# A change to a kernel

A Trainium2 kernel in raw Bass. Each change is traced through the code before it is run; then its result is given, and at the end why.

## The inputs

From the reference program:

~~~python
D_MODEL = 1024
BATCH = 1
SEQ = 256
DEPTH = 2
DEC_BATCH = 8
DEC_SEQ = 1
PAST_LEN = 2048
PAGE_SIZE = 128
D_CONV = D_MODEL
CONV_W = 3
N_HEADS = 4
D_MLSTM = 2 * D_MODEL
DV = D_MLSTM // N_HEADS
DK = DV // 2
D_QK = N_HEADS * DK
CHUNK = 64
D_FF = 2816
EPS = 1e-6
IN_SIZES = (D_CONV, D_CONV, D_CONV, D_QK, D_QK, D_MLSTM, D_MLSTM, N_HEADS, N_HEADS, D_MODEL, D_MODEL)
IN_COLS = 3 * D_CONV + 2 * D_QK + 2 * D_MLSTM + 2 * N_HEADS + 2 * D_MODEL
kernel_name = 'gated_conv_mlstm_macaron_step'
_drawn_inputs = setup_inputs
def setup_inputs(seed: int = 0) -> dict:
    key = jax.random.key(seed)
    ks = jax.random.split(key, 24)
    nrm = lambda k, shp, s: jax.random.normal(k, shp, jnp.float32) * s
    gain = lambda k, shp: 1.0 + 0.05 * jax.random.normal(k, shp, jnp.float32)
    return {
        'x_prompt': nrm(ks[0], (BATCH, SEQ, D_MODEL), 1.0),
        'x_sample': nrm(ks[1], (DEC_BATCH, DEC_SEQ, D_MODEL), 1.0),
        'state_conv': nrm(ks[2], (DEPTH, DEC_BATCH, CONV_W - 1, D_CONV), 1.0),
        'state_mlstm_c': nrm(ks[3], (DEPTH, DEC_BATCH, N_HEADS, DK, DV), 1.0),
        'state_mlstm_n': nrm(ks[4], (DEPTH, DEC_BATCH, N_HEADS, DK), 1.0),
        'state_mlstm_m': nrm(ks[5], (DEPTH, DEC_BATCH, N_HEADS), 1.0),
        'g_ffn1': gain(ks[6], (DEPTH, D_MODEL)),
        'w_ffn1_gu': nrm(ks[7], (DEPTH, D_MODEL, 2 * D_FF), D_MODEL ** -0.5),
        'w_ffn1_down': nrm(ks[8], (DEPTH, D_FF, D_MODEL), D_FF ** -0.5),
        'g_mix': gain(ks[9], (DEPTH, D_MODEL)),
        'w_in': nrm(ks[10], (DEPTH, D_MODEL, IN_COLS), D_MODEL ** -0.5),
        'w_conv': nrm(ks[11], (DEPTH, CONV_W, D_CONV), CONV_W ** -0.5),
        'b_igate': nrm(ks[12], (DEPTH, N_HEADS), 0.1),
        'b_fgate': jnp.linspace(3.0, 6.0, N_HEADS, dtype=jnp.float32) + nrm(ks[13], (DEPTH, N_HEADS), 0.1),
        'g_head': gain(ks[14], (DEPTH, D_MLSTM)),
        'w_proj_a': nrm(ks[15], (DEPTH, D_CONV, D_MODEL), D_CONV ** -0.5),
        'w_proj_b': nrm(ks[16], (DEPTH, D_MLSTM, D_MODEL), D_MLSTM ** -0.5),
        'w_out': nrm(ks[17], (DEPTH, D_MODEL, D_MODEL), D_MODEL ** -0.5),
        'g_ffn2': gain(ks[18], (DEPTH, D_MODEL)),
        'w_ffn2_gu': nrm(ks[19], (DEPTH, D_MODEL, 2 * D_FF), D_MODEL ** -0.5),
        'w_ffn2_down': nrm(ks[20], (DEPTH, D_FF, D_MODEL), D_FF ** -0.5),
        'g_final': gain(ks[21], (D_MODEL,)),
    }
def setup_inputs(seed=0):
    import zlib
    import numpy as np
    out = dict(_drawn_inputs(seed))
    spreads = {}
    factors = {'g_head': 2.923}
    for name, (base, spread) in spreads.items():
        noise = np.random.default_rng([zlib.crc32(name.encode()), seed]).standard_normal(out[name].shape)
        drawn = base * np.exp(spread * noise) if base else spread * noise
        out[name] = __import__('jax').numpy.asarray(drawn.astype(out[name].dtype))
    for name, factor in factors.items():
        out[name] = (out[name] * factor).astype(out[name].dtype)
    return out
~~~

## The kernel

This version passes the check below. Parts that the changes do not touch are left out, as marked.

~~~python
import concourse.bass as bass
from concourse import mybir
from contextlib import ExitStack
F32 = mybir.dt.float32
F32R = mybir.dt.float32r
ACT = mybir.ActivationFunctionType
ALU = mybir.AluOpType
P = 128
DEPTH = 2
D = 1024
NP, NS = 256, 8
T = NP + NS
H, DK, DV = 4, 256, 512
D_FF = 2816
EPS = 1e-6
KT = D // P
FT = D_FF // P
VT_TILES = H * DV // P
# ... lines 19 to 25 left out
FFN_PAIRS = D_FF // GW
# ... lines 27 to 29 left out
FFN_CHUNKS = C_DOWN + DOWN_CHUNKS * DOWN_GROUPS
FFN_GROUPS = 2 * FFN_PAIRS + DOWN_GROUPS
UNIT_GROUPS = D // GW
C_IN = FFN_CHUNKS
C_PA = C_IN + 11 * UNIT_GROUPS * 2
# ... lines 35 to 44 left out
assert CHUNKS % SLOTS == 0 and C_IN % SLOTS == 0 and GROUPS % 2 == 0 and G_IN % 2 == 0
M_TILE = 2 * VT_TILES
WG_TILE = 2 * FT
assert M_TILE + 2 * KT >= WG_TILE + 4
SCRATCH = 2048
AHEAD = 3
U_GB, U_GC, U_XA, U_Q, U_K, U_V, U_O = 0, 1, 2, 3, 4, 5, 7
ORDER_G = {name: G_IN + UNIT_GROUPS * n for n, name in enumerate(["q", "k", "v0", "v1", "gc", "xa", "gb", "o0", "o1", "ga", "gm"])}
PAR_FFN1, PAR_MIX, PAR_FFN2, PAR_CONV, PAR_HEAD, PARS = 0, 8, 16, 24, 48, 64
OP_NORM1, OP_NORM2, OP_YA, OP_MIX, OP_NORM3, OPS = 0, 8, 16, 24, 32, 40
SM_AW, SM_S, SM_N, SM_CV, SM_END = 0, 24, 120, 184, 312
NORMS = 3
def build_program(nc, x_prompt, x_sample, state_conv, state_c, state_n, state_m, g_ffn1, w_gu1, w_dn1,
                  g_mix, w_in, w_conv, b_i, b_f, g_head, w_pa, w_pb, w_out, g_ffn2, w_gu2, w_dn2, g_final,
                  y_prompt, y_sample, conv_p, c_p, n_p, m_p, conv_s, c_s, n_s, m_s):
    with ExitStack() as ctx:
# ... lines 61 to 64 left out
        X = sb("residual", [P, KT, T])
        A_h = sb("operand_hi", [P, KT, T], F32R)
        A_l = sb("operand_lo", [P, KT, T], F32R)
        wide = sb("wide_operand", [P, M_TILE + 2 * KT, T], F32R)
        G_h, G_l = wide[:, 0:FT, :], wide[:, FT:2 * FT, :]
        B_h, B_l = wide[:, 0:VT_TILES, :], wide[:, VT_TILES:2 * VT_TILES, :]
        M_h, M_l = wide[:, M_TILE:M_TILE + KT, :], wide[:, M_TILE + KT:M_TILE + 2 * KT, :]
        v_rows = wide[:, 2 * VT_TILES:2 * VT_TILES + 8, :].rearrange("p a t -> p (a t)")[:, 0:H * DV]
        QK = sb("q_k", [P, 2 * KT, T])
        GA, GM = QK[:, 0:KT, :], QK[:, KT:2 * KT, :]
# ... lines 75 to 77 left out
        U = sb("conv_input", [P, KT, T])
# ... lines 79 to 86 left out
        sq = sb("squares", [P, 2, T])
# ... lines 88 to 90 left out
        ident = sb("identity", [P, P])
# ... lines 92 to 95 left out
        par = sb("parameters", [P, DEPTH * PARS + KT])
        bias_i = sb("bias_i", [H, DEPTH])
        bias_f = sb("bias_f", [H, DEPTH])
        wg = sb("gate_weights", [P, KT, 2 * H])
        wg_h, wg_l = (wide[:, WG_TILE + 2 * i:WG_TILE + 2 * i + 2, :].rearrange("p a t -> p (a t)")[:, 0:KT * 36 + P - 36] for i in range(2))
# ... lines 101 to 114 left out
        u_keep = sb("conv_tail", [P, KT, 2 + NS])
# ... lines 116 to 119 left out
        ps = ctx.enter_context(nc.psum_tensor("psum", [P, 8, 512], F32))
        V_BANK, S_BANK, T_BANK = 4, 5, 6
# ... lines 122 to 145 left out
        cv_t = small[:, SM_CV:SM_END].rearrange("p (t b j) -> p t b j", t=KT, b=NS)
# ... lines 147 to 149 left out
        gf_rows = k_tok[0:KT, 1, 0:P]
        g_rows = QK[:, 0:4, :].rearrange("p a t -> p (a t)")[:, 0:D]
        y_banks = (T_BANK, 0, 2)
        y_rms = ps[:, S_BANK, 0:3]
# ... lines 154 to 156 left out
        num_s = ps[:, S_BANK, 0:P].rearrange("p (h v b) -> p h v b", h=H, v=VPH)
        den_s = ps[:, S_BANK, P:P + H * NS]
        n_rows_ps = ps[0:NS * H, S_BANK, 256:512]
        den_c = ps[:, S_BANK, 160:168].rearrange("p (st h) -> p st h", st=2)
        ms_c = ps[:, S_BANK, 168:176].rearrange("p (st h) -> p st h", st=2)
        np_ps = ps[:, S_BANK, 176:176 + H * KPH]
        npt_ps = ps[0:H * KPH, S_BANK, 256:256 + P]
        w_loaded = [sem(f"w_loaded{i}") for i in range(SLOTS)]
        split_hi = sem("split_hi")
# ... lines 166 to 173 left out
        small_loaded = sem("small_loaded")
        x_ready = sem("residual_ready")
# ... lines 176 to 187 left out
        wg_zero = sem("gate_weights_zero")
        wg_hi = sem("wg_hi")
        wg_ready = sem("wg_ready")
# ... lines 191 to 198 left out
        tr_free = [sem("tr_bank0_free"), sem("tr_bank1_free")]
# ... lines 200 to 203 left out
        n_out_ready = sem("n_out_ready")
# ... lines 205 to 243 left out
        SMALL_LOADS = 5
# ... lines 245 to 247 left out
        def own_step(eng):
            eng.sem_inc(passed, 1)
        def par_loads(eng, l0, l1):
            for i in range(l0, l1):
                for off, n, src in ((PAR_FFN1, 8, g_ffn1[i]), (PAR_MIX, 8, g_mix[i]), (PAR_FFN2, 8, g_ffn2[i]),
                                    (PAR_CONV, 24, w_conv[i].rearrange("j d -> (j d)")), (PAR_HEAD, 16, g_head[i])):
                    at = i * PARS + off
                    eng.dma_start(par_rows[at:at + n, :], src.rearrange("(t p) -> t p", p=P)).then_inc(prep_loaded, 16)
        @block.sync
        def _(sp):
            def load(l, c, slot, dst, src):
                sp.wait_ge(split_lo, l * CHUNKS + c + 1)
                own_step(sp)
                sp.dma_start(dst, src).then_inc(w_loaded[slot], 16)
# ... lines 262 to 277 left out
            def unit(l, c0, col):
                for j in range(8):
                    load(l, c0 + j, j % SLOTS, to(j % SLOTS), rows_of(w_in, l, CK * (j % 2), CK, col + GW * (j // 2)))
            par_loads(sp, 1, DEPTH)
            with sp.Fori(0, DEPTH) as l:
                ffn(l, 0, w_gu1, w_dn1)
                with sp.Fori(0, 4) as i:
                    unit(l, i * 8 + C_IN, i * D + U_Q * D)
                unit(l, C_IN + 32, U_GC * D)
                unit(l, C_IN + 40, U_XA * D)
                unit(l, C_IN + 48, U_GB * D)
                with sp.Fori(0, 2) as i:
                    unit(l, i * 8 + (C_IN + 56), i * D + U_O * D)
                with sp.Fori(0, 2) as i:
                    unit(l, i * 8 + (C_IN + 72), i * D + (GATE_COL + 2 * H))
# ... lines 293 to 305 left out
        def _(pool):
            pool.memset(ident[:, :], 0.0)
            pool.memset(causal[:, :], 0.0)
            pool.drain()
            pool.affine_select(out=ident[:, :], in_=ident[:, :], compare_op=ALU.not_equal, fill=1.0, base=0,
# ... lines 311 to 315 left out
            for s in (x_ready, chunk_done, *pair_free, *tr_free, *c_stored, *stage_stored, n_stored, m_stored, c_new, b_ready):
                pool.sem_inc(s, 1)
            with pool.Fori(0, DEPTH) as l:
                pool.wait_ge(chunk_done, 1 + l * CHUNKS)
                own_step(pool)
                pool.memset(wg_h.bitcast(F32), 0.0)
                pool.memset(wg_l.bitcast(F32), 0.0).then_inc(wg_zero, 1)
                pool.wait_ge(chunk_done, 1 + l * CHUNKS + C_IN)
                own_step(pool)
                pool.memset(v_rows[:, :].bitcast(F32), 0.0).then_inc(v_zero, 1)
# ... lines 326 to 333 left out
                own_step(pool)
# ... lines 335 to 340 left out
        def act_split(act, l, c, slot):
            act.wait_ge(w_loaded[slot], l * (16 * CHUNKS // SLOTS) + (c - slot) * 4 + 16)
            act.activation(hi[slot][:, :], raw[slot][:, :], ACT.Copy).then_inc(split_hi, 1)
        def dve_split(dve, l, c, slot):
# ... lines 345 to 350 stand in the diff
        def l1_states(i, j):
            return () if i < 1 or i > 11 else (0,) * (j == 0) if i == 1 else (1 + j,) if i == 2 else (i,) * (j == 0)
        @block.scalar
        def _(act):
            def ahead(l, c, j):
                act.wait_ge(chunk_done, 1 + l * CHUNKS + c)
                act_split(act, l, c + AHEAD, (j + AHEAD) % SLOTS)
# ... lines 358 to 366 left out
            norm_n = [0]
            def squares(l, q, ready=None):
                n = norm_n[0]
                norm_n[0] += 1
                if ready:
                    act.wait_ge(*ready)
                if q >= 2:
                    act.wait_ge(sums_ready, l * (3 * NORMS) + (n // 4 * 3 + q - 1))
                dst = sq if q else sq_sum
                act.activation(dst[:, :, :], X[:, 2 * q:2 * q + 2, :], ACT.Square).then_inc(sq_ready, 1)
            def operand_his(l, q, off):
                for f in range(2):
                    k = 2 * q + f
                    ins = act.activation(A_h[:, k, :], X[:, k, :], ACT.Copy, scale=par[:, bass.ds(l * PARS + (off + k), 1)])
                ins.then_inc(operand_hi, 1)
            def norm_root_of(l, n):
                act.wait_ge(norm_sum, l * NORMS + (n + 1))
                act.activation(rstd[:, :], ps[:, 7, 0:T], ACT.Sqrt, bias=eps[:, 0:1], scale=1.0 / D).then_inc(norm_root, 1)
            def ffn(l, which, c0, g0, norm, off):
                def pair_of(i, first):
                    for j in range(4):
                        ahead(l, i * 4 + (c0 + j), j)
                        if first and j == 0:
                            norm_root_of(l, norm)
# ... lines 391 to 394 left out
                    act.activation(G_h[:, bass.ds(i * 2, 2), :], val[:, :, :], ACT.Copy).then_inc(hidden_hi, 1)
# ... lines 396 to 398 left out
                for g in range(DOWN_GROUPS):
                    for j in range(DOWN_CHUNKS):
                        c = c0 + C_DOWN + g * DOWN_CHUNKS + j
                        if c + AHEAD < CHUNKS:
                            ahead(l, c, c)
                    if which == 0 or g < 3:
                        squares(l, g, (x_ready, 1 + l * 8 + (which * 4 + g + 1)))
                        operand_his(l, g, off)
            act.wait_ge(const_ready, 1)
            act.wait_ge(prep_tr, 2)
            for half in range(2):
                ins = act.activation(X[:, 4 * half:4 * half + 4, P:2 * P],
                                     ps[:, 2 + half, :].rearrange("p (k t) -> p k t", k=4), ACT.Copy)
# ... lines 412 to 414 left out
            for q in range(3):
                squares(0, q)
                if q == 0:
                    act.wait_ge(prep_copied, 4)
                operand_his(0, q, PAR_FFN1)
# ... lines 420 to 425 stand in the diff
                act.wait_ge(prep_tr, 4)
                act.dma_start(conv_rows, state_conv[bass.ds(l, 1)].rearrange("a b j d -> (a b j) d")).then_inc(small_loaded, 16)
# ... lines 428 to 445 stand in the diff
                        for j in range(2):
                            sample(g, j)
                            ahead(l, c0 + 2 * g + j, 2 * g + j)
# ... lines 449 to 461 stand in the diff
                        act.activation(s_rows[:, :, :], s_rows[:, :, :], ACT.Exp).then_inc(gate_exps, 1)
                        act.dma_start(m_p[bass.ds(l, 1), 0, :].rearrange("a h -> h a"), rows[:, 1, NP - 1:NP],
# ... lines 464 to 470 stand in the diff
                def scale_c(n, s, stores, b, h):
                    act.wait_ge(c_loaded[s], l * (16 * PER_SLOT[s]) + (stores * 16 + 16))
                    act.activation(C[s][:, :, :], C[s][:, :, :], ACT.Copy,
                                   scale=s_bc[:, bass.ds(h, 1), 0, b:b + 1].rearrange("p a c -> p (a c)")).then_inc(c_scaled, 1)
# ... lines 475 to 483 left out
                    return step, lambda g: store_c(i * 4 + (n0 + g), 2 + g, g, h)
                def token_copy(t):
                    act.wait_ge(tr_done, l * 16 + (t + 1))
                    act.activation(token_dst(t), ps[:, T_BANK + t % 2, :], ACT.Copy).then_inc(tr_free[t % 2], 1)
# ... lines 488 to 494 stand in the diff
                    act.activation(decay, decay, ACT.Exp).then_inc(decay_ready, 1)
                def head_square(h):
                    act.wait_ge(av_done, l * H + (h + 1))
                    both = ps[:, T_BANK:T_BANK + 2, :].rearrange("p a (b t) -> p (a b) t", b=2)
# ... lines 499 to 501 left out
                    act.activation(VH[:, VPH * h:VPH * h + VPH, 0:NP], both, ACT.Copy).then_inc(av_read, 1)
                def prompt_state(h):
                    for s in range(KPH):
                        act.wait_ge(cp_done, l * (2 * H) + (2 * h + s + 1))
                        act.activation(stage[:, s, :], ps[:, T_BANK + s, :], ACT.Copy).then_inc(cp_copied, 1)
# ... lines 507 to 530 left out
                unit(C_IN + 32, None, lambda g, j: l1_state(g, 1) if j else None, l1_last)
                unit(C_IN + 40, None, last=lambda g: l1_last(4 + g))
                unit(C_IN + 48, None, last=lambda g: l1_last(8 + g))
                act.wait_ge(n_out_ready, l1())
# ... lines 535 to 537 left out
                act.wait_ge(columns_read, l1())
                act.activation(head_ms[:, :, :], head_ms[:, :, :], ACT.Sqrt, bias=eps[:, 0:1], scale=1.0 / DV).then_inc(head_root, 1)
                act.wait_ge(tail_copied, l1())
# ... lines 541 to 549 left out
                for i in range(2):
                    unit(i * 8 + (C_IN + 56), lambda g: sigmoids(i, g, "o0", act_tmp[:, :, :]), *samples(i, 12))
                act.wait_ge(npt_copied, l1())
                act.dma_start(n_p[bass.ds(l, 1), 0].rearrange("a h (kt p) -> (a h kt) p", p=P), np_row).then_inc(n_stored, 16)
                with act.Fori(0, 2) as i:
                    unit(i * 8 + (C_IN + 72), lambda g: sigmoids(i, g, "ga", QK[:, bass.ds(i * 8 + 2 * g, 2), :]), *samples(i, 20))
# ... lines 556 to 561 left out
                act.wait_ge(hs_sum, l1())
# ... lines 563 to 566 left out
                for g in range(4):
                    for j in range(2):
                        ahead(l, C_WO + 2 * g + j, 2 * g + j)
                    squares(l, g, (pair_free[g % 2], 1 + l * (GROUPS // 2) + (G_WO // 2 + g // 2 + 1)))
                    operand_his(l, g, PAR_FFN2)
                ffn(l, 1, C_FFN2, G_FFN2, 2, PARS + PAR_FFN1)
            norm_n[0] = 3
            squares(DEPTH, 3, (x_ready, 1 + DEPTH * 8))
# ... lines 575 to 582 left out
            act.wait_ge(small_loaded, DEPTH * 16 * SMALL_LOADS)
# ... lines 584 to 590 left out
        def _(dve):
            TT, STT, TS = dve.tensor_tensor, dve.scalar_tensor_tensor, dve.tensor_scalar
            norm_n = [0]
            def ahead(l, c, j):
                dve_split(dve, l, c + AHEAD, (j + AHEAD) % SLOTS)
            def wait_group(l, c_end):
                dve.wait_ge(chunk_done, 1 + l * CHUNKS + c_end)
            def add_squares(l, q):
                n = norm_n[0]
                norm_n[0] += 1
# ... lines 601 to 605 left out
            def operand_los(l, q, off):
                dve.wait_ge(operand_hi, l * (4 * NORMS) + norm_n[0])
                for f in range(2):
                    k = 2 * q + f
                    ins = STT(A_l[:, k, :], X[:, k, :], par_at(l, off + k), A_h[:, k, :].bitcast(F32), ALU.mult, ALU.subtract)
# ... lines 611 to 617 left out
            def ffn(l, which, c0, g0, norm, off):
                def pair_of(i, first):
                    at = l * (2 * FFN_PAIRS) + (i + (which * FFN_PAIRS + 1))
# ... lines 621 to 628 left out
                    dve.wait_ge(gate_done, at)
                    TT(val[:, :, :], act_tmp[:, :, :], pair[1], ALU.mult).then_inc(pair_free[1], 1)
                    dve.wait_ge(hidden_hi, at)
                    TT(G_l[:, bass.ds(i * 2, 2), :], val[:, :, :], G_h[:, bass.ds(i * 2, 2), :].bitcast(F32),
                       ALU.subtract).then_inc(hidden_ready, 1)
# ... lines 634 to 636 left out
                for g in range(DOWN_GROUPS):
                    for j in range(DOWN_CHUNKS):
                        c = c0 + C_DOWN + g * DOWN_CHUNKS + j
                        if c + AHEAD < CHUNKS:
# ... lines 641 to 645 left out
                    STT(x, val[:, :, :], 0.5, x, ALU.mult, ALU.add).then_inc(x_ready, 1)
# ... lines 647 to 651 left out
            TT(pick[:, :], ident[:, 0:NS], ident[:, 32:32 + NS], ALU.add).then_inc(prep_copied, 1)
            for s in (0, 2):
                dve.wait_ge(prep_tr, s + 1)
                n = P if s < 2 else NS
                for half in range(2):
                    ins = dve.tensor_copy(X[:, 4 * half:4 * half + 4, s * P:s * P + n],
                                          ps[:, (0, 2, T_BANK)[s] + half, 0:4 * n].rearrange("p (k t) -> p k t", k=4))
                ins.then_inc(prep_copied, 1)
            dve.wait_ge(prep_tr, 4)
            dve.tensor_copy(par[:, :], ps[:, 4, 0:DEPTH * PARS + KT]).then_inc(prep_copied, 1)
            dve.wait_ge(block1_copied, 1)
            dve.drain()
            for q in range(3):
                add_squares(0, q)
                operand_los(0, q, PAR_FFN1)
            with dve.Fori(0, DEPTH) as l:
                def l1(c=0):
                    return l + (1 + c)
                dve_split(dve, l, 0, 0)
                norm_n[0] = 3
                add_squares(l, 3)
# ... lines 673 to 683 stand in the diff
                        for j in range(2):
                            sample(g, j)
                            ahead(l, c0 + 2 * g + j, 2 * g + j)
                        if evac:
                            wait_group(l, c0 + 2 * g + 2)
                            evac(g)
                        last(g)
                def scaled(dst):
                    def evac(g):
# ... lines 693 to 699 stand in the diff
                        dve.drain()
                        TS(gate_i, gate_i, bias_i[:, bass.ds(l, 1)], None, ALU.add)
                        TS(gate_f, gate_f, bias_f[:, bass.ds(l, 1)], None, ALU.add)
                        dve.drain()
                        TS(gate_mn, gate_f, 0.0, None, ALU.min)
                        dve.drain()
                        STT(gate_na, gate_mn, 2.0, gate_f, ALU.mult, ALU.subtract).then_inc(gate_exp_in, 1)
                    if g == 1:
                        dve.wait_ge(gate_log, l1())
                        TT(gate_lf, gate_mn, gate_ln, ALU.subtract)
                        dve.drain()
                        dve.tensor_tensor_scan(gate_b, ones[0:H, 0:1].broadcast_to([H, NP]), gate_lf[:, 0:NP], 0.0, ALU.mult, ALU.add)
                        dve.drain()
                        TT(aw[:, 0, :], gate_i[:, 0:NP], gate_b, ALU.subtract)
                        dve.drain()
                    if g == 2:
                        dve.tensor_tensor_scan(gate_mx, aw[:, 0, :], aw[:, 0, :], 0.0, ALU.max, ALU.max)
                        TT(s_inter, gate_lf[:, NP:T], m_old[:, :], ALU.add)
                        dve.drain()
                        dve.wait_ge(m_stored, 1 + l * 32)
                        TS(rows[:, 0, :], gate_mx, -1.0, None, ALU.mult)
                        TT(rows[:, 1, :], gate_b, gate_mx, ALU.add)
                        TT(m_new[:, :], s_inter, gate_i[:, NP:T], ALU.max)
                        dve.drain()
                        TT(s_rows[:, 0, :], s_inter, m_new[:, :], ALU.subtract)
                        TT(s_rows[:, 1, :], gate_i[:, NP:T], m_new[:, :], ALU.subtract)
                        TS(s_rows[:, 2, :], m_new[:, :], -1.0, None, ALU.mult).then_inc(gate_rows, 1)
                def norm_part(g, j):
                    if (g, j) == (0, 1):
# ... lines 729 to 736 stand in the diff
                for p in range(2):
                    dve.wait_ge(pair_free[p], 1 + l * (GROUPS // 2) + (ORDER_G["v0"] // 2))
                TS(q_s[:, :, :, :].rearrange("p h k b -> p (h k) b"), QK[:, 0:KT, NP:T], DK ** -0.5, None, ALU.mult)
                for kt in range(KPH):
                    TT(wk_s[:, :, kt, :], QK[:, KT + kt:2 * KT:KPH, NP:T], s_bc[:, :, 1, :], ALU.mult)
# ... lines 742 to 750 left out
                with dve.Fori(0, 2) as i:
                    unit(i * 8 + (C_IN + 16), scaled(lambda g: VH[:, bass.ds(i * 8 + 2 * g, 2), :]))
                def sample_state(n, s, b, h):
                    dve.wait_ge(c_scaled, l * (NS * H) + (n + 1))
                    dve.wait_ge(vbc_done, l * (NS * H) + (n + 1))
                    for kt in range(KPH):
                        w = wk_s[:, bass.ds(h, 1), kt, b:b + 1].rearrange("p a c -> p (a c)")
                        ins = STT(C[s][:, kt, :], ps[:, V_BANK, :], w, C[s][:, kt, :], ALU.mult, ALU.add)
# ... lines 759 to 763 left out
                        sample_state(n, n % 2, 4 + n // H, n % H)
                    if i >= 4 and i % 2 == 0 and j == 0:
                        head_score((i - 4) // 2)
# ... lines 767 to 773 stand in the diff
                    STT(decay[:, 0:NP], ps[:, T_BANK + 1, 0:NP], aw_t[:, 0, 0, h:h + 1], causal[:, :], ALU.add, ALU.min)
                    STT(decay[:, NP:NP + P], ps[:, T_BANK + 1, P:NP], aw_t[:, 0, 1, h:h + 1], causal[:, 0:P],
                        ALU.add, ALU.min).then_inc(decay_arg, 1)
                    for st in range(2):
                        kk = k_tok[:, st, h * DK:(h + 1) * DK]
                        TS(kk, kk, aw_t[:, 1, st, h:h + 1], None, ALU.mult)
                def head_score(h):
                    dve.wait_ge(decay_ready, l * H + (h + 1))
                    STT(score, ps[:, T_BANK, 0:NP + P], DK ** -0.5, decay, ALU.mult, ALU.mult).then_inc(score_ready, 1)
# ... lines 783 to 794 left out
                def head_diagonals():
                    dve.wait_ge(head_root, l1())
# ... lines 797 to 800 left out
                    for half in range(2):
                        for x in range(4):
                            ins = TS(diag[half][:, x, :], ident[:, :], head_f[:, x % 2, 2 * half + x // 2:2 * half + x // 2 + 1], None, ALU.mult)
                        ins.then_inc(diag_ready, 1)
                def sample_den():
                    dve.wait_ge(den_done, l1())
                    d = den_s.rearrange("p (h b) -> p h b", h=H)
                    TT(r_den[:, :, :], d, s_bc[:, :, 2, :], ALU.max)
                    dve.drain()
                    STT(r_den[:, :, :], d, -1.0, r_den[:, :, :], ALU.mult, ALU.max)
                    dve.drain()
                    dve.reciprocal(r_den[:, :, :], r_den[:, :, :])
                    dve.wait_ge(n_stored, 1 + l * (16 * (H + 1)))
                    dve.tensor_copy(n_out, n_rows_ps).then_inc(n_out_ready, 1)
                def l1_last(i):
                    if i == 0:
                        for t in range(4):
                            v_row_lo(t)
                        sample_den()
# ... lines 820 to 825 left out
                def gb_evac(g):
                    for f in range(2):
                        k = 2 * g + f
                        w = [par_at(l, PAR_CONV + KT * j + k) for j in range(3)]
                        TS(val[:, f, :], U[:, k, :], w[2], None, ALU.mult)
                    for j in (1, 0):
                        dve.drain()
                        for f in range(2):
                            k = 2 * g + f
                            w = par_at(l, PAR_CONV + KT * j + k)
# ... lines 836 to 846 left out
                unit(C_IN + 32, gc_evac, l1_state, l1_last)
                unit(C_IN + 40, xa_evac, lambda g, j: l1_state(4 + g, j), lambda g: l1_last(4 + g))
                unit(C_IN + 48, gb_evac, lambda g, j: l1_state(8 + g, j), lambda g: l1_last(8 + g))
# ... lines 850 to 853 left out
                dve.wait_ge(tail_done, l1())
                for s in range(2):
                    dve.wait_ge(stage_stored[s], 1 + l * (16 * STAGE_STORES) + 16 * H)
                dve.tensor_copy(stage[0:2 + NS, :, :], ps[0:2 + NS, T_BANK:T_BANK + 2, :]).then_inc(tail_copied, 1)
                head_diagonals()
                dve.wait_ge(n_read, l1())
                for i in range(2):
                    def o_evac(g):
                        tile = i * 8 + 2 * g
                        heads = VH[:, tile:tile + 2, 0:NP]
                        if tile == 0:
                            dve.wait_ge(npt_done, l1())
                            dve.tensor_copy(np_row, npt_ps).then_inc(npt_copied, 1)
                            dve.wait_ge(factors_done, l * 2 + 2)
                        TT(heads, heads, ps[:, T_BANK + i:T_BANK + i + 1, (g // 2) * NP:(g // 2 + 1) * NP].broadcast_to([P, 2, NP]), ALU.mult)
# ... lines 869 to 878 left out
                        TT(B_l[:, bass.ds(tile, 2), 0:NP], val[:, :, 0:NP], B_h[:, bass.ds(tile, 2), 0:NP].bitcast(F32),
                           ALU.subtract).then_inc(b_ready, 1)
                    unit(i * 8 + (C_IN + 56), o_evac, samples(i, 12))
                with dve.Fori(0, 2) as i:
                    unit(i * 8 + (C_IN + 72), scaled(lambda g: QK[:, bass.ds(i * 8 + 2 * g, 2), :]), samples(i, 20))
# ... lines 884 to 887 left out
                for q in range(4):
                    TT(A_l[:, 2 * q:2 * q + 2, :], U[:, 2 * q:2 * q + 2, :], A_h[:, 2 * q:2 * q + 2, :].bitcast(F32),
                       ALU.subtract).then_inc(operand_ready, 2)
# ... lines 891 to 894 left out
                own_step(dve)
# ... lines 896 to 912 left out
                dve.wait_ge(hs_root, l1())
# ... lines 914 to 923 left out
                TT(B_l[:, :, NP:T], hs_f, B_h[:, :, NP:T].bitcast(F32), ALU.subtract).then_inc(b_ready, 1)
                def mix(g, idx):
# ... lines 926 to 931 left out
                    TT(M_l[:, idx, :], val[:, :, :], M_h[:, idx, :].bitcast(F32), ALU.subtract).then_inc(operand_ready, 2)
# ... lines 933 to 944 left out
                ffn(l, 1, C_FFN2, G_FFN2, 2, PARS + PAR_FFN1)
            norm_n[0] = 3
# ... lines 947 to 952 left out
            for s in range(3):
                n = P if s < 2 else NS
                dve.wait_ge(y_tr, s + 1)
                for half in range(2):
                    cols = slice(half * 512, (half + 1) * 512)
                    STT(y_rows[0:n, s, cols], ps[0:n, y_banks[s] + half, :], y_scale[0:n, s:s + 1], g_rows[0:n, cols],
                        ALU.mult, ALU.mult).then_inc(y_copied, 1)
        @block.tensor
        def _(pe):
            def product(l, c, slot, n, out, src_h, src_l, k0, first, last, then=None):
# ... lines 963 to 965 left out
                for f in range(2):
                    cols = slice(f * P, (f + 1) * P)
                    for k in range(n):
                        a, z = first and k == 0, last and k == n - 1
                        pe.matmul(out[:, f, :], w_h[:, k, cols], src_h[:, k0 + k, :], start=a, stop=False)
                        pe.matmul(out[:, f, :], w_h[:, k, cols], src_l[:, k0 + k, :], start=False, stop=False)
                        ins = pe.matmul(out[:, f, :], w_l[:, k, cols], src_h[:, k0 + k, :], start=False, stop=z)
# ... lines 973 to 1006 left out
            for s in range(3):
                n = P if s < 2 else NS
                for k in range(KT):
                    src = x_rows[:, s, k * P:(k + 1) * P] if s < 2 else xs_rows[:, k * P:(k + 1) * P]
                    ins = pe.transpose(ps[:, (0, 2, T_BANK)[s] + k // 4, (k % 4) * n:(k % 4 + 1) * n], src, ident[0:n, 0:n])
                ins.then_inc(prep_tr, 1)
            pe.wait_ge(prep_loaded, 16 * PREP_LOADS)
            pe.transpose(ps[:, 4, 0:P], par_rows, ident[:, :])
            pe.transpose(ps[:, 4, P:P + KT], gf_rows, ident[0:KT, 0:KT]).then_inc(prep_tr, 1)
            pe.wait_ge(prep_copied, 4)
            pe.wait_ge(block1_copied, 1)
            pe.transpose(ps[0:KT, 4, 0:KT], gf_rows[:, 0:KT], ident[0:KT, 0:KT]).then_inc(num_done, 2)
            with pe.Fori(0, DEPTH) as l:
                def l1(c=0):
                    return l + (1 + c)
                ffn(l, 0, 0, 0, OP_NORM1, 0)
                def unit(c0, g0, before=lambda g, s: None, after=lambda g, s: None, end=lambda g: None):
                    for g in range(4):
                        for j in range(2):
                            before(g, j)
                            if j == 0:
                                group_free(l, g0 + g // 2, g % 2)
                            product(l, c0 + 2 * g + j, (2 * g + j) % SLOTS, CK, pair[g % 2], A_h, A_l, CK * j, j == 0, j == 1)
                            after(g, j)
                        end(g)
                unit(C_IN, G_IN // 2, lambda g, j: operand(l, OP_NORM2 + CK * (j + 1)) if g == 0 else None,
                     lambda g, j: norm_sums(l, 1) if (g, j) == (0, 0) else None)
                pe.wait_ge(wg_ready, l1())
                for k in range(KT):
                    cols = slice(36 * k, 36 * k + P)
                    o = ps[:, T_BANK, 0:T]
                    pe.matmul(o, wg_h[:, cols], A_h[:, k, :], start=k == 0, stop=False)
                    pe.matmul(o, wg_h[:, cols], A_l[:, k, :], start=False, stop=False)
                    ins = pe.matmul(o, wg_l[:, cols], A_h[:, k, :], start=False, stop=k == KT - 1)
                ins.then_inc(gates_done, 1)
                unit(C_IN + 8, ORDER_G["k"] // 2)
                pe.wait_ge(gate_exps, l1())
                pe.wait_ge(small_loaded, l * (16 * SMALL_LOADS) + 16 * SMALL_LOADS)
                own_step(pe)
                for kind in range(3):
                    for st in range(2):
                        at = SM_AW + kind * 8 + st * 4
                        pe.transpose(ps[:, T_BANK, at:at + H], aw[:, kind, st * P:(st + 1) * P], ident[0:H, 0:H])
                for h in range(H):
                    at = SM_S + 24 * h
                    pe.matmul(ps[:, T_BANK, at:at + 24], ident[0:H, h:h + 1].broadcast_to([H, P]),
                              s_rows[:, :, :], start=True, stop=True)
                for kt in range(KPH):
                    at = SM_N + 32 * kt
                    pe.transpose(ps[:, T_BANK, at:at + 32], n_old[:, kt * P:(kt + 1) * P], ident[0:NS * H, 0:NS * H])
                for k in range(KT):
                    at = SM_CV + 16 * k
                    ins = pe.transpose(ps[:, T_BANK, at:at + 16], conv_rows[:, k * P:(k + 1) * P], ident[0:2 * NS, 0:2 * NS])
                ins.then_inc(small_done, 1)
# ... lines 1061 to 1069 stand in the diff
                        elif t < 8:
                            src = QK[:, KT + (t // 2 - 2) * 4 + x, (t % 2) * P:(t % 2 + 1) * P]
# ... lines 1072 to 1078 stand in the diff
                        for p in range(2):
                            pe.wait_ge(tr_free[p], 1 + l * 8 + 8)
                    else:
                        pe.wait_ge(cp_copied, l * (2 * H) + 2 * h)
                    for st in range(2):
                        for kt in range(KPH):
                            pe.matmul(ps[:, T_BANK, st * NP:st * NP + NP - st * P],
                                      QK[:, KT + h * KPH + kt, st * P:(st + 1) * P],
                                      QK[:, h * KPH + kt, st * P:NP], start=kt == 0, stop=kt == KPH - 1)
                    pe.matmul(ps[:, T_BANK + 1, 0:NP], ident[0:H, h:h + 1].broadcast_to([H, P]),
                              rows[:, 0, :], start=True, stop=True).then_inc(score_done, 1)
                def values(h):
                    pe.wait_ge(score_ready, l * H + (h + 1))
                    for v in range(VPH):
                        out = ps[:, T_BANK + v // 2, (v % 2) * NP:(v % 2 + 1) * NP]
# ... lines 1094 to 1098 left out
                    for tt in range(2):
                        for st in range(tt + 1):
                            at = st * NP + (tt - st) * P
                            pe.matmul(den_c[:, tt, h:h + 1], score[:, at:at + P], ones[:, 0:1], start=st == 0, stop=st == tt)
                def head_columns(h):
                    pe.wait_ge(av_read, l * H + (h + 1))
                    for tt in range(2):
                        for v in range(VPH):
                            at = (v % 2) * NP + tt * P
                            ins = pe.matmul(ms_c[:, tt, h:h + 1], stage[:, v // 2, at:at + P], ones[:, 0:1],
                                            start=v == 0, stop=v == VPH - 1)
                    ins.then_inc(columns_done, 1)
                def prompt_state(h):
# ... lines 1112 to 1115 left out
                    for n in range(KPH * h, KPH * h + KPH):
                        for st in range(2):
                            ins = pe.matmul(ps[:, T_BANK + n % 2, :], k_tok[:, st, n * P:(n + 1) * P],
                                            v_tok[:, st, h * DV:(h + 1) * DV], start=st == 0, stop=st == 1)
                        ins.then_inc(cp_done, 1)
                def broadcast_v(n, b, h):
                    pe.wait_ge(c_new, 1 + l * (NS * H) + n)
                    pe.matmul(ps[:, V_BANK, :], pick[:, b:b + 1].broadcast_to([P, P]),
                              v_rows[:, bass.ds(h * DV, DV)], start=True, stop=True).then_inc(vbc_done, 1)
# ... lines 1125 to 1132 left out
                def sample_den():
                    pe.wait_ge(qn_ready, l1())
                    pe.matmul(den_s, ones[:, :], qn_sum[:, :, :], start=True, stop=True)
                    for kt in range(KPH):
                        ins = pe.transpose(n_rows_ps[:, kt * P:(kt + 1) * P], n_new[:, kt, :, :].rearrange("p h b -> p (h b)"), ident[:, :])
                    ins.then_inc(den_done, 1)
                def samples(i, n0):
                    h = i + (n0 - 12) // 4
                    return (lambda g, j: None if j else broadcast_v(i * 4 + (n0 + g), g, h),
                            lambda g, j: numerator(i * 4 + (n0 + g), 2 + g, g, h) if j else None)
                def l1_before(i, j):
# ... lines 1144 to 1153 stand in the diff
                        numerator(n, n % 2, 4 + n // H, n % H)
                    if i >= 5 and i % 2 == 1 and j == 0:
                        head_columns((i - 5) // 2)
                        prompt_state((i - 5) // 2)
                def l1_end(i):
                    if i == 0:
                        for p in range(2):
                            pe.wait_ge(pair_free[p], 1 + l * (GROUPS // 2) + ORDER_G["gc"] // 2)
# ... lines 1162 to 1169 stand in the diff
                        values((i - 4) // 2)
                unit(C_IN + 32, ORDER_G["gc"] // 2, l1_before, l1_after, l1_end)
                unit(C_IN + 40, ORDER_G["xa"] // 2, lambda g, j: l1_before(4 + g, j), lambda g, j: l1_after(4 + g, j),
                     lambda g: l1_end(4 + g))
                unit(C_IN + 48, ORDER_G["gb"] // 2, lambda g, j: l1_before(8 + g, j), lambda g, j: l1_after(8 + g, j),
                     lambda g: l1_end(8 + g))
                pe.wait_ge(cp_copied, l * (2 * H) + 2 * H)
                for k in range(KT):
                    ins = pe.transpose(ps[0:2 + NS, T_BANK + k // 4, (k % 4) * P:(k % 4 + 1) * P], u_keep[:, k, :], ident[:, :])
                ins.then_inc(tail_done, 1)
                def factors():
                    pe.wait_ge(columns_read, l1())
                    pe.transpose(npt_ps, np_col[:, :], ident[:, :]).then_inc(npt_done, 1)
                    pe.wait_ge(tail_copied, l1())
                    for half in range(2):
                        pe.wait_ge(diag_ready, l * 2 + (half + 1))
                        for x in range(4):
                            ins = pe.matmul(ps[:, T_BANK + half, x * P:(x + 1) * P], ones[:, :], diag[half][:, x, :], start=True, stop=True)
                        ins.then_inc(factors_done, 1)
                for i in range(2):
                    unit(i * 8 + (C_IN + 56), i * 2 + ORDER_G["o0"] // 2, *samples(i, 12),
                         lambda g: factors() if (i, g) == (0, 0) else None)
                with pe.Fori(0, 2) as i:
                    unit(i * 8 + (C_IN + 72), i * 2 + ORDER_G["ga"] // 2, *samples(i, 20))
# ... lines 1194 to 1201 left out
                pe.wait_ge(hs_sum_ready, l1())
                pe.matmul(den_s, ones[:, :], h_sum[:, :, :], start=True, stop=True).then_inc(hs_sum, 1)
                pe.wait_ge(b_ready, 1 + l * 9 + 9)
                own_step(pe)
# ... lines 1206 to 1217 left out
            def y_transposes(s, tiles):
                n = P if s < 2 else NS
                for k in tiles:
                    ins = pe.transpose(ps[0:n, y_banks[s] + k // 4, (k % 4) * P:(k % 4 + 1) * P], X[:, k, s * P:s * P + n], ident[:, :])
                return ins
            pe.wait_ge(pair_free[0], 1 + DEPTH * (GROUPS // 2))
            pe.wait_ge(x_ready, 1 + DEPTH * 8 - 1)
            for s in range(2):
                y_transposes(s, range(KT - 2))
# ... lines 1227 to 1232 left out
            for s in range(3):
                y_transposes(s, range(KT - 2, KT) if s < 2 else range(KT)).then_inc(y_tr, 1)
# ... lines 1235 to 1239 left out
def kernel(**inputs):
# ... lines 1241 to 1249 left out
    for i, shape in enumerate(OUTPUTS):
# ... lines 1251 to 1254 left out
~~~

## The check

Each version is built for the chip and then run in the instruction-level simulator with its race detector on. The run must end, and the outputs must be finite and agree with the reference within bounds. A version can fail by a data race, a semaphore race, a deadlock, NaN or inf, wrong values, a read of memory that it has not written, or a refusal by the build. The simulator fills memory that was never written with NaN and refuses most reads of bytes that still belong to an earlier tile. The race detector takes semaphore waits and drains, with what follows from them, as order. Queue order serves between TensorE's matmuls and transposes, except in the row-tile case below; on another engine it does not order a compute instruction's write after an earlier compute instruction's read, whatever the distance. It also counts as data races, when nothing orders them, two engines on one PSUM bank and 32-partition quadrant, reads included; two matmuls from different row tiles of one tiling mode into one bank and quadrant; and two Pool instructions in which different Q7 cores both read or both write the same 16 partitions, the cores being counted from each operand's start partition. A wait on an engine's compute instruction covers its earlier compute instructions. Most reads of SBUF or PSUM bytes last written under another tensor's name are refused, padding included.

## Change 1, to the kernel above

~~~diff
--- before.py
+++ after.py
@@ -345,6 +345,8 @@
             dve.wait_ge(split_hi, l * CHUNKS + c + 1)
             dve.tensor_tensor(lo[slot][:, :], raw[slot][:, :], hi[slot][:, :].bitcast(F32),
                               ALU.subtract).then_inc(split_lo, 1)
+        def token_bank(t):
+            return (T_BANK, T_BANK + 1, V_BANK, S_BANK)[t] if t < 4 else T_BANK + t % 2
         def token_dst(t):
             n, dst = (t - 4, k_tok) if t < 8 else (t - 8, v_tok)
             return dst[:, n % 2, (n // 2) * 512:(n // 2 + 1) * 512]
@@ -420,6 +422,12 @@
             with act.Fori(0, DEPTH) as l:
                 def l1(c=0):
                     return l + (1 + c)
+                act_split(act, l, 0, 0)
+                norm_n[0] = 3
+                squares(l, 3, (x_ready, 1 + l * 8))
+                operand_his(l, 3, PAR_FFN1)
+                for c in range(1, AHEAD):
+                    act_split(act, l, c, c)
                 act.wait_ge(chunk_done, 1 + l * CHUNKS)
                 act.dma_start(n_old[:, :], state_n[bass.ds(l, 1)].rearrange("a b h k -> (a b h) k")).then_inc(small_loaded, 16)
                 act.dma_start(m_old[:, :], state_m[bass.ds(l, 1)].rearrange("a b h -> h (a b)"), allow_slow_non_contiguous=True).then_inc(small_loaded, 16)
@@ -428,18 +436,6 @@
                 act.dma_start(wg[:, :, :], w_in[bass.ds(l, 1), :, GATE_COL:GATE_COL + 2 * H].rearrange(
                     "a (k p) n -> p (a k) n", p=P)).then_inc(small_loaded, 16)
                 act.dma_start(conv_s[bass.ds(l, 1), :, 0, :], state_conv[bass.ds(l, 1), :, 1, :]).then_inc(small_loaded, 16)
-                act_split(act, l, 0, 0)
-                norm_n[0] = 3
-                squares(l, 3, (x_ready, 1 + l * 8))
-                operand_his(l, 3, PAR_FFN1)
-                for c in range(1, AHEAD):
-                    act_split(act, l, c, c)
-                act.wait_ge(wg_zero, l1())
-                act.wait_ge(small_loaded, l * (16 * SMALL_LOADS) + 16 * SMALL_LOADS)
-                for part, w0 in enumerate((0, 32)):
-                    ins = act.activation(wg_h[:, 0:KT * 36].rearrange("p (k c) -> p k c", c=36)[:, :, w0:w0 + H],
-                                         wg[:, :, part * H:part * H + H], ACT.Copy)
-                ins.then_inc(wg_hi, 1)
                 ffn(l, 0, 0, 0, 0, PAR_MIX)
                 def unit(c0, evac, sample=lambda g, s: None, last=lambda g: None):
                     for g in range(4):
@@ -449,13 +445,21 @@
                         if evac:
                             evac(g)
                         last(g)
+                def gate_weights(g):
+                    if g == 1:
+                        act.wait_ge(wg_zero, l1())
+                        act.wait_ge(small_loaded, l * (16 * SMALL_LOADS) + 16 * SMALL_LOADS)
+                        for part, w0 in enumerate((0, 32)):
+                            ins = act.activation(wg_h[:, 0:KT * 36].rearrange("p (k c) -> p k c", c=36)[:, :, w0:w0 + H],
+                                                 wg[:, :, part * H:part * H + H], ACT.Copy)
+                        ins.then_inc(wg_hi, 1)
                 def gate_part(g):
-                    if g == 1:
+                    if g == 0:
                         act.wait_ge(gate_exp_in, l1())
                         act.activation(gate_ex, gate_na, ACT.Exp)
                         act.drain()
                         act.activation(gate_ln, gate_ex, ACT.Ln, bias=ones[0:H, 0:1]).then_inc(gate_log, 1)
-                    if g == 3:
+                    if g == 2:
                         act.wait_ge(gate_rows, l1())
                         act.activation(aw[:, 1, :], aw[:, 0, :], ACT.Exp, bias=rows[:, 0, NP - 1:NP])
                         act.activation(aw[:, 2, :], rows[:, 1, :], ACT.Exp, scale=-1.0)
@@ -464,7 +468,7 @@
                                       allow_slow_non_contiguous=True).then_inc(m_stored, 16)
                         act.dma_start(m_s[bass.ds(l, 1)].rearrange("a b h -> h (a b)"), m_new[:, :],
                                       allow_slow_non_contiguous=True).then_inc(m_stored, 16)
-                unit(C_IN, None, lambda g, j: norm_root_of(l, 1) if (g, j) == (0, 1) else None)
+                unit(C_IN, None, lambda g, j: norm_root_of(l, 1) if (g, j) == (0, 1) else None, gate_weights)
                 unit(C_IN + 8, None, last=gate_part)
                 with act.Fori(0, 2) as i:
                     unit(i * 8 + (C_IN + 16), None)
@@ -488,7 +492,7 @@
                 def v_row_hi(t):
                     act.wait_ge(v_zero, l1())
                     act.wait_ge(tr_done, l * 16 + (t + 1))
-                    act.activation(v_rows[0:NS, t * 512:(t + 1) * 512], ps[0:NS, T_BANK + t % 2, :],
+                    act.activation(v_rows[0:NS, t * 512:(t + 1) * 512], ps[0:NS, token_bank(t), :],
                                    ACT.Copy).then_inc(v_hi, 1)
                 def head_exps(h):
                     act.wait_ge(decay_arg, l * H + (h + 1))
@@ -673,11 +677,6 @@
                 operand_los(l, 3, PAR_FFN1)
                 for c in range(1, AHEAD):
                     dve_split(dve, l, c, c)
-                dve.wait_ge(wg_hi, l1())
-                for part, w0 in enumerate((0, 32)):
-                    at = [t[:, 0:KT * 36].rearrange("p (k c) -> p k c", c=36)[:, :, w0:w0 + H] for t in (wg_l, wg_h)]
-                    ins = TT(at[0], wg[:, :, part * H:part * H + H], at[1].bitcast(F32), ALU.subtract)
-                ins.then_inc(wg_ready, 1)
                 ffn(l, 0, 0, 0, 0, PAR_MIX)
                 def unit(c0, evac, sample=lambda g, s: None, last=lambda g: None):
                     for g in range(4):
@@ -693,7 +692,7 @@
                         TT(dst(g), pair[g % 2], rstd_2, ALU.mult).then_inc(pair_free[g % 2], 1)
                     return evac
                 def gate_part(g):
-                    if g == 0:
+                    if g == -1:
                         dve.wait_ge(gates_done, l1())
                         TT(gate_i, ps[0:H, T_BANK, 0:T], rstd[0:H, :], ALU.mult)
                         TT(gate_f, ps[32:32 + H, T_BANK, 0:T], rstd[32:32 + H, :], ALU.mult)
@@ -729,8 +728,16 @@
                         norm_reciprocal(l, 1)
                         rs = rstd[:, :].rearrange("p (a t) -> p a t", a=1)
                         TT(rstd_sq, rs, rs, ALU.mult)
-                unit(C_IN, scaled(lambda g: QK[:, 2 * g:2 * g + 2, :]), norm_part)
-                unit(C_IN + 8, scaled(lambda g: QK[:, 8 + 2 * g:10 + 2 * g, :]), last=gate_part)
+                def gate_weights(g):
+                    if g == 1:
+                        dve.wait_ge(wg_hi, l1())
+                        for part, w0 in enumerate((0, 32)):
+                            at = [t[:, 0:KT * 36].rearrange("p (k c) -> p k c", c=36)[:, :, w0:w0 + H] for t in (wg_l, wg_h)]
+                            ins = TT(at[0], wg[:, :, part * H:part * H + H], at[1].bitcast(F32), ALU.subtract)
+                        ins.then_inc(wg_ready, 1)
+                unit(C_IN, scaled(lambda g: QK[:, 2 * g:2 * g + 2, :]), norm_part, gate_weights)
+                unit(C_IN + 8, scaled(lambda g: QK[:, 8 + 2 * g:10 + 2 * g, :]),
+                     lambda g, j: gate_part(-1) if (g, j) == (0, 1) else None, gate_part)
                 dve.wait_ge(small_done, l1())
                 dve.tensor_copy(small[:, :], ps[:, T_BANK, 0:SM_END]).then_inc(small_copied, 1)
                 dve.drain()
@@ -767,7 +774,7 @@
                 def v_row_lo(t):
                     dve.wait_ge(v_hi, l * 4 + (t + 1))
                     cols = slice(t * 512, (t + 1) * 512)
-                    TT(v_rows[32:32 + NS, cols], ps[0:NS, T_BANK + t % 2, :], v_rows[0:NS, cols].bitcast(F32),
+                    TT(v_rows[32:32 + NS, cols], ps[0:NS, token_bank(t), :], v_rows[0:NS, cols].bitcast(F32),
                        ALU.subtract).then_inc(tr_free[t % 2], 1)
                 def head_decay(h):
                     dve.wait_ge(score_done, l * H + (h + 1))
@@ -1061,9 +1068,10 @@
                 with pe.Fori(0, 2) as i:
                     unit(i * 8 + (C_IN + 16), i * 2 + ORDER_G["v0"] // 2)
                 def tokens(t):
-                    if t < 2:
+                    if t < 4:
                         pe.wait_ge(small_copied, l1())
-                    pe.wait_ge(tr_free[t % 2], 1 + l * 8 + t // 2)
+                    else:
+                        pe.wait_ge(tr_free[t % 2], 1 + l * 8 + t // 2)
                     for x in range(4):
                         if t < 4:
                             src = VH[:, t * 4 + x, NP:T]
@@ -1072,7 +1080,7 @@
                         else:
                             src = VH[:, (t // 2 - 4) * 4 + x, (t % 2) * P:(t % 2 + 1) * P]
                         rows_n = NS if t < 4 else P
-                        ins = pe.transpose(ps[0:rows_n, T_BANK + t % 2, x * P:(x + 1) * P], src, ident[:, :])
+                        ins = pe.transpose(ps[0:rows_n, token_bank(t), x * P:(x + 1) * P], src, ident[:, :])
                     ins.then_inc(tr_done, 1)
                 def scores(h):
                     if h == 0:
@@ -1144,10 +1152,12 @@
                     if (i, j) == (1, 0):
                         for p in range(2):
                             pe.wait_ge(tr_free[p], 1 + l * 8 + 2)
-                        pe.wait_ge(n_out_ready, l1())
+                        sample_den()
                     for n in l1_states(i, j):
                         broadcast_v(n, 4 + n // H, n % H)
                 def l1_after(i, j):
+                    if (i, j) == (1, 1):
+                        pe.wait_ge(n_out_ready, l1())
                     for n in l1_states(i, 0) if j else ():
                         numerator(n, n % 2, 4 + n // H, n % H)
                     for n in l1_states(i, 1) if j else ():
@@ -1162,8 +1172,6 @@
                     if i < 4:
                         for t in range(4 * i, 4 * i + 4):
                             tokens(t)
-                    if i == 0:
-                        sample_den()
                     if i >= 3 and i % 2 == 1 and i < 11:
                         scores((i - 3) // 2)
                     if i >= 4 and i % 2 == 0:
~~~

### Trace

1. Hunks in order.
- `token_bank(t)`: tokens 0 to 3 use PSUM banks 6, 7, 4, 5. Later tokens use 6 and 7.
- ACT layer start: `act_split(act, l, 0, 0)`, `squares(l, 3, ...)`, `operand_his` and splits 1, 2 move in front of `act.wait_ge(chunk_done, 1 + l * CHUNKS)` and the small loads.
- ACT `wg_h` writes move into `gate_weights`, g == 1 of `unit(C_IN, ...)`.
- ACT gate parts move from g 1 and 3 to 0 and 2.
- `v_row_hi` and `v_row_lo` read `token_bank(t)`.
- DVE `wg_l` writes move to g == 1 of `unit(C_IN, ...)`. The first gate block moves to (0, 1) of the k unit.
- PE `tokens`: t < 4 waits only `small_copied`, and `tr_free` is kept for t ≥ 4.
- PE `sample_den` moves to `l1_before(1, 0)`. The `n_out_ready` wait moves to `l1_after(1, 1)`.

2. Do tokens 0 to 3 find their banks free?
- Bank 6: DVE's `tensor_copy(small, ps[:, T_BANK, ...])` carries `small_copied`, and PE waits for it.
- Bank 7: ACT's `norm_root_of` reads it, and DVE continues from `norm_root` before `small_copied`.
- Bank 4: in layer 0 DVE copied the parameters out (`prep_copied`). In layer 1 its last readers are DVE's `sample_state` instructions of the layer before, which are earlier on DVE.
- Bank 5: printed readers are DVE ones, apart from ACT's `v_row_hi`, which `v_row_lo` follows. ACT's part around `hs_sum` is left out, but DVE waits `hs_root` afterwards.
- A wait on DVE's copy covers all of these, so the dropped `tr_free` wait is replaced.

3. Do later writes wait for the token reads? `v_row_lo` increments `tr_free[0]` for t = 0, 2 and `tr_free[1]` for t = 1, 3. `l1_before(1, 0)` waits for 1 + 8l + 2 on both, hence for all four reads. After that, `sample_den` may write bank 5 and `broadcast_v(0)` bank 4. `v_row_lo` follows `v_hi`, so ACT's reads are covered too. Token 4 waits 1 + 8l + 2, the count after token 2. Each parity still receives 8 increments a layer.

4. Does `sample_den` deadlock or collide? DVE's `l1_last(0)` runs the four `v_row_lo`, then waits `den_done`. PE reaches its part after those `tr_free` increments. Until `n_out_ready`, PE writes bank 4 and the product pairs. The first `numerator` into bank 5 comes at (1, 1), behind `pe.wait_ge(n_out_ready, l1())`. DVE increments that in `l1_last(0)`, before any group 1 work, so no cycle arises.

5. Gate weights. Tiles 44 to 47 of `wide` hold `wg_h` and `wg_l`. G ends at tile 43, and `v_rows` covers a range starting at 32 whose 2048 elements end inside tile 39. M reaches 47 but is written later, in `mix`. ACT still waits `wg_zero` and all `small_loaded`; DVE waits `wg_hi`, which also still covers its `m_old` read; PE waits `wg_ready` after the q unit. The order of producers holds.

6. Gate steps, with c0 = C_IN + 8. DVE waits `gates_done` before its split of c0 + 4. PE needs only chunks up to c0 - 1 and `wg_ready` for that, all available. ACT's `last(0)` waits `gate_exp_in`, after its own split of c0 + 4, so DVE can continue. DVE's g == 1 then finds `gate_log`. ACT's g == 2 waits `gate_rows` from DVE's g == 2, whose splits ACT has already supplied. This closes without a cycle. Where the gate buffers lie is left out.

7. Now the ACT layer start. `act_split` contains one wait: `act.wait_ge(w_loaded[slot], ...)`. It writes `hi[slot]`. In the steady state the release of `hi` comes from `ahead`: `act.wait_ge(chunk_done, 1 + l * CHUNKS + c)`, then split c + 3. The factor `(c - slot) * 4` with 16 per load gives SLOTS = 4. The wait 1 + c means that product c - 1 is done (one initial increment by Pool), and c - 1 is the old user of slot (c + 3) % 4. The match is exact.

8. What has ACT waited for when layer 1 starts? In the last down projection, `if c + AHEAD < CHUNKS: ahead(l, c, c)` runs last for c = CHUNKS - 4. It waits 1 + CHUNKS - 4, so product CHUNKS - 5 is done, and it fills slot 3 with chunk CHUNKS - 1. For which = 1 and g = 3 no `squares` follows (`if which == 0 or g < 3`). The next ACT instruction is layer 1's `act_split(act, l, 0, 0)`, into `hi[0]`. The last user of slot 0 is product CHUNKS - 4, which PE may be executing.

9. Does another wait order it?
- `w_loaded[0]` for the new chunk comes from SP, which waits `split_lo` ≥ CHUNKS + 1. That semaphore counts DVE's splits, which free `raw`. Its initial value is left out, but even if it demanded split CHUNKS - 1, that split depends on product CHUNKS - 5 only, through `split_hi`.
- The `x_ready` seen in `squares(l, 2)` concerns down group 2. Product CHUNKS - 4 belongs to group 3: 22 row tiles in pieces of CK = 4 (KT = 8 in two pieces) need about six chunks per group.
- The removed protection was `act.wait_ge(chunk_done, 1 + l * CHUNKS)`, which stood before the split and now follows it.

Nothing orders ACT's write of `hi[0]` after PE's matmul reads of the same bytes.

10. Are splits 1 and 2 exposed too? They follow `squares(l, 3, (x_ready, 1 + l * 8))`. That increment comes after DVE evacuated the last group, hence after every product. They are safe. `sq` and `A_h` in `squares` and `operand_his` have the same `x_ready` cover. DVE's own split 0 into `lo[0]` follows its last evacuation and is safe. Only chunk 0 on ACT is open, and only for l = 1; in layer 0 no earlier user exists.

11. Forecast. The bank changes, the moved gate blocks and `sample_den` close. The fault is at the layer boundary: ACT overwrites `hi[0]` with layer 1's chunk 0 while PE may read it for chunk CHUNKS - 4. The missing order exists on every schedule. The overlap is also likely in time, since the load can finish early and ACT is idle. Wrong products could follow, but the detector should report a data race first.

Verdict before the run: it fails with a data race (chance of passing: 4 in 100).

### Result

The version failed with a data race.

~~~text
RaceCondition: Single-core race (core 0)
WRITE(hi_ring0) without proper synchronization with prior op READ(hi_ring0) which is PE instruction #6544, but this WRITE is only synchronized with PE instructions through #6542.
Prior Instruction I-10830 :  PE Matmult out=[dt.float32@psum_set+1024:[[4096, 128], [1, 264]]] in=[dt.float32r@wide_operand_set+7920:[[12672, 128], [1, 264]], dt.float32r@hi_ring0_set:[[1024, 128], [1, 128]]] start_tensor_calc=False stop_tensor_calc=False tile_size=(128, 128) tile_position=(0, 0) 
Current Instruction I-1667 : ACT Activation wait:S[w_loaded0]>=R[Activation_tmp_1664] out=[dt.float32r@hi_ring0_set:[[1024, 128], [1, 1024]]] in=[dt.float32@raw_ring0_set:[[1024, 128], [1, 1024]], 0, 1, 0] func=ActivationFunctionType.Copy  update:S[split_hi]++1
  F
~~~

## Trying a fix

Steps 8 and 9 found this: ACT I-1667 writes `hi_ring0`, waiting on `w_loaded0`, while PE #6544 may read it and order reaches only #6542. A repair must supply completion of product CHUNKS - 4, and need not wait for the last three products.

~~~diff
--- before.py
+++ after.py
@@ -423,4 +423,5 @@
                 def l1(c=0):
                     return l + (1 + c)
+                act.wait_ge(chunk_done, 1 + l * (CHUNKS - 3))
                 act_split(act, l, 0, 0)
                 norm_n[0] = 3
~~~

With DEPTH = 2 the count is 1 for l = 0, which Pool supplies, and CHUNKS - 2 for l = 1, reached when product CHUNKS - 4 ends. That product needs no chunk of the next layer, so no cycle arises. Splits 1 and 2 stay behind `x_ready`. The remaining risk is a second fault that this one hid, in the moved gate parts, whose buffers stand in left-out lines, or in the banks of tokens 2 and 3. Chance of passing: 84 in 100.

The patched version passed the check.

The run confirms order between product CHUNKS - 4 and split 0; the patched version was not run on a chip. The patch cures the fault and adds no more order than needed, and no part of the change is given up. `1 + l * (CHUNKS - 3)` is tied to DEPTH = 2: at l = 2 it would fall three short of the 2 * CHUNKS - 2 needed. The forecast's risk in the gate buffers was a guess at left-out lines.

## Why change 1 failed

Before the change, `act.wait_ge(chunk_done, 1 + l * CHUNKS)` stood before the split and covered every product of the layer before, so the old reader of slot 0 was covered too.

The rule is on the Trainium skill's architecture page: engines run in parallel and synchronize only through semaphores. A load's semaphore shows that the new chunk has arrived, not that PE has finished with the old one. A chip could therefore overwrite weights under a matmul. That harm was not run.

The trace in hindsight. The forecast was right, and steps 8 and 9 decided it; both hold. The patched version keeps the moved gate blocks, `token_bank` and the moved `sample_den`, so steps 2 to 6 agree with a simulator pass, which says nothing about the chip. Step 10 agrees with it too, since splits 1 and 2 got no new wait. Step 9 left the initial value of `split_lo` open and bounded it instead. Step 2 rested partly on left-out lines around `hs_sum`, and step 6 left the gate buffers' placement unseen.

To carry over. When work at a loop start is moved ahead of a wait, check at the second trip whether that wait released a ring slot whose last reader is in the previous trip's tail; a wait on the new data's load does not by itself show that the old reader has finished; it does so only where the load was itself ordered after that reader.
